# A change to a kernel

A Trainium2 kernel in Tile for eight cores. Each change is traced through the code before it is run; then its result is given, and at the end why.

## The inputs

From the reference program:

~~~python
D_MODEL = 1024
BATCH = 1
SEQ = 512
DEPTH = 2
D_MIX = D_MODEL
HEAD_DIM = 64
RET_HEADS = 4
RET_WIDTH = RET_HEADS * HEAD_DIM
RET_CHUNK = 128
ROPE_BASE = 10000.0
NSA_HEADS = 8
NSA_KV_HEADS = 2
NSA_GROUP = NSA_HEADS // NSA_KV_HEADS
NSA_WIDTH = NSA_HEADS * HEAD_DIM
NSA_KV_WIDTH = NSA_KV_HEADS * HEAD_DIM
CMP_LEN = 32
CMP_STRIDE = 16
SEL_LEN = 64
N_SELECT = 16
WINDOW = 512
NSA_QBLOCK = 64
N_BRANCH = 3
FORCE_SCORE = 1.0e4
LRU_WIDTH = D_MIX - RET_WIDTH - NSA_WIDTH
LRU_BLOCKS = 4
LRU_BLOCK_DIM = LRU_WIDTH // LRU_BLOCKS
CONV_WIDTH = 4
LRU_C = 8.0
DEEPNORM_ALPHA = (2.0 * DEPTH) ** 0.25
DEEPNORM_BETA = (8.0 * DEPTH) ** -0.25
LN_EPS = 1e-5
IN_SIZES = (RET_WIDTH,) * 4 + (NSA_WIDTH,) + (NSA_KV_WIDTH,) * 6 + (NSA_WIDTH, NSA_HEADS * N_BRANCH, LRU_WIDTH, LRU_WIDTH)
D_IN = sum(IN_SIZES)
IN_SPLIT_POINTS = tuple(int(v) for v in np.cumsum(IN_SIZES)[:-1])
kernel_name = "hybrid_retention_nsa_rglru_deepnorm"
_drawn_inputs = setup_float32
def setup_float32(seed: int = 0) -> dict:
    key = jax.random.key(0)
    ks = jax.random.split(key, 16)
    f32 = jnp.float32
    x = jax.random.normal(ks[0], (BATCH, SEQ, D_MODEL), f32)
    w_in = jax.random.normal(ks[1], (DEPTH, D_MODEL, D_IN), f32) * D_MODEL ** -0.5
    w_out = jax.random.normal(ks[2], (DEPTH, D_MIX, D_MODEL), f32) * (D_MIX ** -0.5) * DEEPNORM_BETA
    ln_g = 1.0 + 0.02 * jax.random.normal(ks[3], (DEPTH, D_MODEL), f32)
    ln_b = 0.02 * jax.random.normal(ks[4], (DEPTH, D_MODEL), f32)
    nsa_cmp_pos = 0.1 * jax.random.normal(ks[5], (DEPTH, 2, CMP_LEN, HEAD_DIM), f32)
    nsa_cmp_w = jax.random.normal(ks[6], (DEPTH, 2, CMP_LEN * HEAD_DIM, HEAD_DIM), f32) * (CMP_LEN * HEAD_DIM) ** -0.5
    lru_conv_w = jax.random.normal(ks[7], (DEPTH, CONV_WIDTH, LRU_WIDTH), f32) * CONV_WIDTH ** -0.5
    lru_conv_b = 0.02 * jax.random.normal(ks[8], (DEPTH, LRU_WIDTH), f32)
    lru_w_a = jax.random.normal(ks[9], (DEPTH, LRU_BLOCKS, LRU_BLOCK_DIM, LRU_BLOCK_DIM), f32) * LRU_BLOCK_DIM ** -0.5
    lru_b_a = 0.02 * jax.random.normal(ks[10], (DEPTH, LRU_WIDTH), f32)
    lru_w_x = jax.random.normal(ks[11], (DEPTH, LRU_BLOCKS, LRU_BLOCK_DIM, LRU_BLOCK_DIM), f32) * LRU_BLOCK_DIM ** -0.5
    lru_b_x = 0.02 * jax.random.normal(ks[12], (DEPTH, LRU_WIDTH), f32)
    u = jax.random.uniform(ks[13], (DEPTH, LRU_WIDTH), f32, minval=0.9, maxval=0.999)
    a0 = u ** (1.0 / LRU_C)
    lru_lambda = jnp.log(a0) - jnp.log1p(-a0)
    return {"x": x, "w_in": w_in, "w_out": w_out, "ln_g": ln_g, "ln_b": ln_b,
            "nsa_cmp_pos": nsa_cmp_pos, "nsa_cmp_w": nsa_cmp_w,
            "lru_conv_w": lru_conv_w, "lru_conv_b": lru_conv_b,
            "lru_w_a": lru_w_a, "lru_b_a": lru_b_a, "lru_w_x": lru_w_x, "lru_b_x": lru_b_x,
            "lru_lambda": lru_lambda}
def setup_float32(seed=0):
    import zlib
    import numpy as np
    out = dict(_drawn_inputs(seed))
    spreads = {}
    factors = {'nsa_cmp_pos': 4.876, 'lru_conv_b': 4.288, 'lru_b_a': 64.0, 'lru_b_x': 64.0}
    for name, (base, spread) in spreads.items():
        noise = np.random.default_rng([zlib.crc32(name.encode()), seed]).standard_normal(out[name].shape)
        drawn = base * np.exp(spread * noise) if base else spread * noise
        out[name] = __import__('jax').numpy.asarray(drawn.astype(out[name].dtype))
    for name, factor in factors.items():
        out[name] = (out[name] * factor).astype(out[name].dtype)
    return out
def setup_inputs():
    return {k: jnp.asarray(v).astype(jnp.bfloat16) for k, v in setup_float32(0).items()}
~~~

## The kernel

This version passes the check below.

~~~python
import numpy as np
import ml_dtypes
from concourse import mybir, bass
from concourse.libnrt import ArmIdentity
from concourse.kernels.custom_comms.operand import get_peer_info
BF = mybir.dt.bfloat16
F32 = mybir.dt.float32
ACT = mybir.ActivationFunctionType
OP = mybir.AluOpType
AX = mybir.AxisListType
G8 = [list(range(8))]
ET = mybir.EngineType
NARM = 512
ALPHA = 4.0 ** 0.25
NEG = float(np.asarray(-1e30, ml_dtypes.bfloat16))
C_RQ, C_RK, C_RV, C_GL, C_LG, C_NG, C_RG, C_NQ, C_LX, C_KV, C_END = 0, 192, 384, 448, 451, 512, 576, 640, 704, 768, 896
R_BA, R_BX, R_LAM, R_CB, R_CW, R_G, R_B = 0, 2, 4, 6, 8, 12, 28
def input_shard_spec():
    return {}
def _bf(a):
    return np.ascontiguousarray(a.astype(np.float32)).astype(ml_dtypes.bfloat16)
def _consts():
    c = {}
    q = np.arange(128)[:, None]
    k = np.arange(128)[None, :]
    ident = np.eye(128)
    mask = np.where(k > q, NEG, 0.0)
    mm = np.tile(np.eye(64), (2, 2))
    ones = np.ones((128, 128))
    c["ident"] = _bf(ident)
    t = np.arange(512).reshape(4, 128)
    n = np.arange(128)
    cm = np.where((16 * n[None, None, :] + 31 > t[:, :, None]) | (n[None, None, :] > 30), NEG, 0.0)
    c["cm"] = _bf(np.concatenate([np.stack([mm, ones, ones / 1024, ident * ALPHA], 1), cm.transpose(1, 0, 2)], 1))
    inv = 1.0 / (10000.0 ** (np.arange(32) / 32.0))
    pos = np.arange(512)
    ang = pos[None, :] * inv[:, None]
    cos, sin = np.cos(ang), np.sin(ang)
    base = np.concatenate([cos, cos, -sin, sin], 0)
    kt, qt = [], []
    for h in range(4):
        lg = np.log(1.0 - 2.0 ** (-5.0 - h))
        kt.append(base * np.exp(-pos * lg)[None, :] * 0.125)
        qf = base * np.exp(pos * lg)[None, :]
        for hf in range(2):
            qt.append(qf.reshape(128, 8, 64)[:, :, 32 * hf:32 * hf + 32].reshape(128, 256))
    sel = np.zeros((2, 128, 32))
    for d in range(128):
        sel[(d % 64) // 32, d, d % 32] = 1
    blob = []
    for p in range(8):
        ql = (64 * np.arange(2)[:, None] + 32 * (p % 2) + np.arange(32)[None, :]).reshape(-1)
        rmask = (np.arange(128)[:, None] <= ql[None, :]) * 1.0
        g0 = np.full((128, 1), 1.0 if p < 4 else 0.0)
        gs = np.zeros((128, 64))
        gs[64 * (p // 4) + np.arange(64), np.arange(64)] = 1
        rowm = (np.arange(128)[:, None] >= 31) * 1.0
        blob.append(np.concatenate([kt[p // 2], qt[p], rmask, sel[p % 2], g0, 1.0 - g0, rowm, rowm, gs, mask], 1))
    c["blob"] = _bf(np.stack(blob))
    return c
def kernel(tc, ins, outs):
    nc = tc.nc
    out = outs[0]
    cn = {k: nc.inline_tensor(v, name="k_" + k) for k, v in _consts().items()}
    V, A, T, P, S = nc.vector, nc.scalar, nc.tensor, nc.gpsimd, nc.sync
    pid = S.partition_id()
    rh = pid // 2
    hf = pid % 2
    ppid = P.partition_id()
    prh = ppid // 2
    phf = ppid % 2
    vpid = V.partition_id()
    vh = vpid % 2
    apid = A.partition_id()
    ag = apid // 4
    tpid = T.partition_id()
    th = tpid % 2
    with tc.sbuf_pool(name="cst", bufs=1) as cp, tc.sbuf_pool(name="wts", bufs=1) as wp, \
            tc.sbuf_pool(name="act", bufs=1) as ap, tc.sbuf_pool(name="tmp", bufs=1) as tp, \
            tc.psum_pool(name="ps", bufs=8) as pp:
        def psum(shape, dt=F32):
            return pp.tile(shape, dt, tag="ps", name="ps")
        idt = cp.tile([128, 128], BF, name="idt")
        S.dma_start(out=idt[:], in_=cn["ident"][:])
        ident = idt[:]
        xn = cp.tile([128, 4, 1024], BF, name="xn")
        for i in range(4):
            S.dma_start(out=xn[:, i, :], in_=ins["x"][0, 128 * i:128 * i + 128, :])
        prow = cp.tile([64, 128], BF, name="prow")
        V.memset(prow[:], 0.0)
        wz = ap.tile([128, 512], BF, name="wz")
        V.memset(wz[:], 0.0)
        wy = ap.tile([1, 4], BF, name="wy")
        V.memset(wy[:, bass.ds(vh, 1)], 0.0)
        A.copy(wy[:, bass.ds(2 + ag, 1)], wz[0:1, 0:1])
        PR = ap.tile([128, 4, 256], BF, name="PR")
        V.memset(PR[:], 0.0)
        Yr = ap.tile([128, 2, 128], BF, name="Yr")
        V.memset(Yr[:], 0.0)
        On = ap.tile([128, 3, 4, 128], BF, name="On")
        V.memset(On[:], 0.0)
        KVx = [ap.tile([128, 34, 16], BF, name=f"KVx{l}") for l in range(2)]
        posr = cp.tile([64, 128], BF, name="posr")
        for r, nm in ((R_BA, "lru_b_a"), (R_BX, "lru_b_x"), (R_LAM, "lru_lambda")):
            P.dma_start(out=prow[r:r + 2, :].rearrange("l (c e) -> l c e", c=4),
                        in_=ins[nm][:, bass.ds(ppid * 32, 32)].unsqueeze(1).to_broadcast([2, 4, 32]))
        P.dma_start(out=prow[R_CB:R_CB + 2, 64:128], in_=ins["lru_conv_b"][:, bass.ds(prh * 64, 64)])
        P.dma_start(out=prow[R_CW:R_CW + 4, :].rearrange("q (h c) -> q h c", h=2),
                    in_=ins["lru_conv_w"][:, :, bass.ds(prh * 64, 64)].rearrange("l (q h) c -> (l q) h c", h=2))
        P.dma_start(out=prow[R_G:R_G + 16, :], in_=ins["ln_g"][:].rearrange("l (k p) -> (l k) p", p=128))
        P.dma_start(out=prow[R_B:R_B + 16, :], in_=ins["ln_b"][:].rearrange("l (k p) -> (l k) p", p=128))
        for j in range(2):
            for l in range(2):
                P.dma_start(out=posr[32 * l:32 * l + 32, 64 * j:64 * j + 64], in_=ins["nsa_cmp_pos"][l, j])
        W, WO, CW = [], [], []
        for l in range(2):
            W.append(wp.tile([128, 8, C_END], BF, name=f"W{l}"))
            WO.append(wp.tile([128, 8, 1024], BF, name=f"WO{l}"))
            CW.append(wp.tile([128, 32, 64], BF, name=f"CW{l}"))
        def seg(l, dst, off, n, ks=slice(0, 8)):
            S.dma_start(out=W[l][:, ks, dst:dst + n],
                        in_=ins["w_in"][l, :, off].rearrange("(k p) c -> p k c", p=128)[:, ks, :])
        def load_w1(l, mid=None):
            for h in range(2):
                seg(l, C_KV, bass.ds(pid * 128 + 1536, 128), 128, slice(4 * h, 4 * h + 4))
            seg(l, C_NQ, bass.ds(pid * 64 + 1024, 64), 64)
            seg(l, C_LX, bass.ds(rh * 64 + 2840, 64), 64)
            seg(l, C_RK, bass.ds(rh * 64 + 256, 64), 64)
            if mid:
                mid()
        def load_w1b(l):
            seg(l, C_RQ, bass.ds(rh * 64, 64), 64)
            seg(l, C_LG, bass.ds(pid * 32 + 3096, 32), 32)
        def load_w2(l):
            seg(l, C_RV, bass.ds(rh * 64 + 512, 64), 64)
            seg(l, C_GL, bass.ds(pid * 3 + 2816, 3), 3)
            seg(l, C_NG, bass.ds(pid * 64 + 2304, 64), 64)
            seg(l, C_RG, bass.ds(rh * 64 + 768, 64), 64)
        def swap(l, b, E):
            E.tensor_copy(W[l][:, :, b + 64:b + 96], W[l][:, :, b + 32:b + 64])
            E.tensor_copy(W[l][:, :, b + 96:b + 128], W[l][:, :, b:b + 32])
        def load_cw(l):
            for j in range(2):
                S.dma_start(out=CW[l][64 * j:64 * j + 64, :, :],
                            in_=ins["nsa_cmp_w"][l, j].rearrange("(l d) e -> d l e", d=64))
        def load_wo(l):
            wo = ins["w_out"]
            S.dma_start(out=WO[l][0:64], in_=wo[l, 256:768, :].rearrange("(t p) c -> p t c", p=64))
            S.dma_start(out=WO[l][64:96], in_=wo[l, 768:1024, :].rearrange("(t p) c -> p t c", p=32))
            for f in range(2):
                S.dma_start(out=WO[l][96:128, 4 * f:4 * f + 4, :],
                            in_=wo[l, 0:256, :].rearrange("(t f p) c -> f p t c", p=32, f=2)[f])
        blob = cp.tile([128, 1060], BF, name="blob")
        ktab, qtab, rmask, sel = blob[:, 0:512], blob[:, 512:768], blob[:, 768:832], blob[:, 832:864]
        gse = blob[:, 868:932]
        maskS = blob[:, 932:1060]
        wbr = cp.tile([64, 2, 2, 32], BF, name="wbr")
        def load_mid():
            S.dma_start(out=blob[:], in_=cn["blob"][bass.ds(pid, 1)].rearrange("o p f -> (o p) f"))
            for j, nm in enumerate(("lru_w_a", "lru_w_x")):
                S.dma_start(out=wbr[:, j, :, :],
                            in_=ins[nm][:, bass.ds(rh, 1), :, bass.ds(hf * 32, 32)].rearrange("l o d e -> (o d) l e"))
        load_w1(0, load_mid)
        cm = cp.tile([128, 8, 128], BF, name="cm")
        mm, ones, onesm, identa = (cm[:, i, :] for i in range(4))
        cmask = cm[:, 4:8, :]
        XT = [ap.tile([128, 8, 512], BF, name=f"XT{l}") for l in range(2)]
        pw = psum([128, 512])
        for _ in range(2):
            T.matmul(pw[:, 0:256], wz[:, 0:128], wz[:, bass.ds(th * 32, 256)], start=True, stop=True)
            T.matmul(pw[:], wz[:, 0:128], wz[:], start=True, stop=True)
        for i in range(4):
            ps = psum([128, 8, 128], BF)
            for k in range(8):
                T.transpose(ps[:, k, :], xn[:, i, 128 * k:128 * k + 128], ident)
            (V.tensor_copy, A.copy)[i % 2](XT[0][:, :, 128 * i:128 * i + 128], ps[:])
        zer = ap.tile([128, 128], F32, name="zer")
        P.memset(zer[:], 0.0)
        st0 = {}
        gsel = cp.tile([128, 4], F32, name="gsel")
        def prep_a():
            ptp = psum([128, 64], BF)
            T.transpose(ptp[:], prow[:], ident[0:64, 0:64])
            pf = cp.tile([128, 64], F32, name="pf")
            V.tensor_copy(pf[:], ptp[:])
            hb = cp.tile([128, 4], F32, name="hb")
            V.tensor_scalar(hb[:], pf[:, 0:4], 0.5, None, OP.mult)
            lam = pf[:, R_LAM:R_LAM + 2]
            sp = cp.tile([128, 3, 2], F32, name="sp")
            A.activation(sp[:, 0, :], lam, ACT.Abs)
            A.activation(sp[:, 0, :], sp[:, 0, :], ACT.Exp, scale=-1.0)
            A.activation(sp[:, 0, :], sp[:, 0, :], ACT.Ln, bias=1.0)
            A.activation(sp[:, 2, :], sp[:, 0, :], ACT.Tanh)
            V.tensor_scalar(sp[:, 1, :], lam, -1.0, 0.0, OP.mult, OP.max)
            eps4 = cp.tile([128, 2], F32, name="eps4")
            P.memset(eps4[:], -0.5)
            wb = cp.tile([128, 2, 96], BF, name="wb")
            for h in range(2):
                P.tensor_copy(wb[64 * h:64 * h + 64, :, 0:64].rearrange("p l (j c) -> p l j c", j=2), wbr[:].rearrange("p j l c -> p l j c"))
            P.tensor_copy(wb[:, :, 64:96], sel.unsqueeze(1).to_broadcast([128, 2, 32]))
            WB = [wb[:, l, :] for l in range(2)]
            LWs, ZCB = [], []
            for l in range(2):
                lw = cp.tile([128, 2, 96], BF, name=f"lw{l}")
                zcb = cp.tile([128, 128], BF, name=f"zcb{l}")
                LWs.append(lw)
                ZCB.append(zcb)
            GT = cp.tile([128, 2, 2, 8], F32, name="GT")
            P.tensor_copy(GT[:], pf[:, R_G:R_G + 32].rearrange("p (j l k) -> p l j k", j=2, l=2))
            cs = cp.tile([128, 2], F32, name="cs")
            st0.update(hb=hb, cs=cs, eps4=eps4, WB=WB, LWs=LWs, ZCB=ZCB, GT=GT, pf=pf, sp=sp)
        def prep_lw(l):
            for pr in range(2):
                c = R_CW + 2 * l + 1 - pr
                V.tensor_scalar(st0["LWs"][l][:, pr, :], st0["WB"][l], st0["pf"][:, c:c + 1], None, OP.mult)
            V.tensor_scalar(st0["ZCB"][l][:], zer[:], st0["pf"][:, R_CB + l:R_CB + l + 1], None, OP.add)
        def prep_cs():
            sp = st0["sp"]
            V.tensor_tensor(sp[:, 1, :], sp[:, 0, :], sp[:, 1, :], OP.add)
            V.tensor_scalar(st0["cs"][:], sp[:, 1, :], -4.0, None, OP.mult)
        def prep_pos():
            ptq = psum([128, 64], BF)
            T.transpose(ptq[:], posr[:], ident[0:64, 0:64])
            for l in range(2):
                V.tensor_copy(KVx[l][:, 0:34:33, :], ptq[:, 32 * l:32 * l + 32].rearrange("p (a b) -> p a b", a=2))
        Qg = ap.tile([128, 512], BF, name="Qg")
        LX = ap.tile([128, 516], BF, name="LX")
        P.memset(LX[:, 0:4], 0.0)
        Vt = ap.tile([128, 3, 4, 65], BF, name="Vt")
        P.memset(Vt[:, :, :, 64:65], 1.0)
        VC = ap.tile([128, 65], BF, name="VC")
        P.memset(VC[:], 0.0)
        P.memset(VC[:, 64:65], 1.0)
        KC = ap.tile([128, 128], BF, name="KC")
        P.memset(KC[:], 0.0)
        VCT = ap.tile([64, 128], BF, name="VCT")
        P.memset(VCT[:], 0.0)
        scr = XT[0][:, 0, :]
        dum = cp.tile([128, 3], F32, name="dum")
        V.memset(dum[:], 1.0)
        def preload(f):
            A.activation(dum[:, 2:3], dum[:, 0:1], f)
        resid = None
        def warm(n, rhs):
            ps = psum([128, 512])
            for _ in range(n):
                T.matmul(ps[:], ident, rhs, start=True, stop=True)
        def layer(l, resid):
            xt = XT[l]
            w = W[l]
            psA, psB = psum([128, 256]), psum([128, 256])
            psq = psum([128, 512])
            def kvh(ps, k, t):
                T.matmul(ps[:], w[:, k, C_KV:C_KV + 128], xt[:, k, 256 * t:256 * t + 256], start=(k == 0), stop=(k == 7))
            def full(ps, c, ks=range(8)):
                for k in ks:
                    T.matmul(ps[:], w[:, k, c:c + 128], xt[:, k, :], start=(k == 0), stop=(k == 7))
            if l == 0:
                swap(0, C_RK, V)
            k1 = 4 if l == 0 else 6
            for k in range(k1):
                kvh(psA, k, 0)
                kvh(psB, k, 1)
            for k in range(k1, 8):
                kvh(psA, k, 0)
            for k in range(k1, 8):
                kvh(psB, k, 1)
            mine = [tp.tile([128, 256], BF, name=f"mine{t}") for t in range(2)]
            for t, ps in enumerate((psA, psB)):
                A.copy(mine[t][:], ps[:])
            KV = ap.tile([128, 8, 512], BF, name=f"KV{l}")
            with tc.collective(replica_groups=G8, shared_outs=[KV[:]], sems=2) as cc:
                for t in range(2):
                    cc.remote_dma_broadcast_einops(KV[:, :, 256 * t:256 * t + 256], mine[t][:], remote_sem=cc.sems[t], repeat="R p f -> S p R f")
                for t in range(2):
                    cc.wait_inc(cc.sems[t], 16, acquire=[KV[:, :, 256 * t:256 * t + 256]])
            if l == 0:
                V.tensor_copy(cm[0:1, 0, 0:1], mine[0][0:1, 0:1])
                S.dma_start(out=cm[:], in_=cn["cm"][:])
                load_w1b(0)
                load_cw(0)
                load_w2(0)
                load_wo(0)
                load_w1(1)
                load_w1b(1)
                for b in (C_RK, C_RQ):
                    swap(1, b, P)
            else:
                V.tensor_copy(WO[1][0:1, 0, 0:1], mine[1][0:1, 0:1])
                load_wo(1)
            full(psq, C_NQ)
            QL = tp.tile([128, 512], BF, name="QL")
            A.copy(QL[:], psq[:])
            if l == 0:
                prep_a()
                V.tensor_copy(gsel[:], blob[:, 864:868])
            V.tensor_copy(LX[0:64, 4:516], QL[64:128, :])
            V.tensor_copy(LX[64:128, 3:515], QL[64:128, :])
            V.tensor_scalar(Qg[0:64, :], QL[0:64, :], gsel[0:64, 0:1], 0.125, OP.mult, OP.mult)
            V.tensor_scalar(Qg[64:128, :], QL[0:64, :], gsel[0:64, 1:2], 0.125, OP.mult, OP.mult)
            hb, cs, eps4, WB, LWs, ZCB, GT = (st0[k] for k in ("hb", "cs", "eps4", "WB", "LWs", "ZCB", "GT"))
            psk2 = psum([128, 512])
            full(psk2, C_RK)
            if l == 0:
                prep_lw(0)
            Kr = tp.tile([128, 512], BF, name="Kr")
            V.tensor_tensor(Kr[:], psk2[:], ktab, OP.mult)
            if l == 0:
                prep_pos()
            Qr0 = tp.tile([128, 256], BF, name="Qr0")
            Qr = tp.tile([128, 256], BF, name="Qr")
            def rq():
                psq2 = psum([128, 256])
                for k in range(8):
                    T.matmul(psq2[:], w[:, k, C_RQ:C_RQ + 128],
                             xt[:, k, :].rearrange("p (r c) -> p r c", c=64)[:, :, bass.ds(th * 32, 32)], start=(k == 0), stop=(k == 7))
                V.tensor_tensor(Qr0[:], psq2[:], qtab, OP.mult)
            pq_ = []
            def rq2():
                pq = psum([128, 256])
                T.matmul(pq[:], mm, Qr0[:], start=True, stop=True)
                pq_.append(pq)
            tr, ti, tg, aa, tl, a2, uu, gg, ac, beta, hh_, hg = (
                tp.tile([128, 128], F32, name=n) for n in ("tr", "ti", "tg", "aa", "tl", "a2", "uu", "gg", "ac", "beta", "hh", "hg"))
            csl = cs[:, l:l + 1]
            def lru_mm():
                pl = psum([128, 3, 128])
                for j in range(3):
                    js = slice(32 * j, 32 * j + 32)
                    for step in range(3):
                        for c in range(4):
                            o = pl[32 * c:32 * c + 32, j, :]
                            if step < 2:
                                T.matmul(o, LWs[l][:, step, js], LX[:, 3 - 2 * step + 128 * c:131 - 2 * step + 128 * c],
                                         start=(step == 0), stop=False, tile_position=(0, 32 * c))
                            else:
                                T.matmul(o, WB[l][:, js], ZCB[l][:], start=False, stop=True, tile_position=(0, 32 * c))
                return pl
            def lru_act(pl):
                A.activation(tr[:], pl[:, 0, :], ACT.Tanh, bias=hb[:, l:l + 1], scale=0.5)
                A.activation(ti[:], pl[:, 1, :], ACT.Tanh, bias=hb[:, 2 + l:3 + l], scale=0.5)
                A.activation(aa[:], tr[:], ACT.Exp, scale=csl, bias=csl)
                A.activation(tl[:], tr[:], ACT.Tanh, scale=csl, bias=csl)
                P.tensor_tensor(a2[:], aa[:], aa[:], OP.mult)
                P.tensor_tensor(a2[:], a2[:], tl[:], OP.mult)
                P.tensor_tensor(a2[:], a2[:], tl[:], OP.add)
            def lru_u(pl):
                V.scalar_tensor_tensor(uu[:], ti[:], 1.0, pl[:, 2, :], OP.add, OP.mult)
            def lg_mm():
                plg = psum([128, 128])
                for k in range(8):
                    for c in range(4):
                        T.matmul(plg[32 * c:32 * c + 32, :], w[:, k, C_LG:C_LG + 32], xt[:, k, 128 * c:128 * c + 128],
                                 start=(k == 0), stop=(k == 7), tile_position=(0, 32 * c))
                return plg
            def lru_scan():
                P.tensor_tensor(uu[:], uu[:], beta[:], OP.mult)
                V.tensor_tensor_scan(hh_[:], aa[:], uu[:], 0.0, OP.mult, OP.add)
                for c in (1, 2, 3):
                    carry(c)
                V.scalar_tensor_tensor(hh_[:], ac[:], car[:, 0:1], hh_[:], OP.mult, OP.add)
            def lg_act(plg):
                A.activation(tg[:], plg[:], ACT.Tanh, scale=0.5)
                V.scalar_tensor_tensor(gg[:], tg[:], 1.0, plg[:], OP.add, OP.mult)
                P.tensor_tensor(hg[:], hh_[:], gg[:], OP.mult)
            def lru_beta():
                A.activation(beta[:], a2[:], ACT.Sqrt, scale=-0.0625)
                preload(ACT.Tanh)
            tgg = tp.tile([128, 512], F32, name="tgg")
            ngs = tp.tile([128, 512], F32, name="ngs")
            SG = tp.tile([128, 512], BF, name="SG")
            gt = tp.tile([128, 4, 3], F32, name="gt")
            def ng():
                psg = psum([128, 512])
                full(psg, C_NG, range(4))
                yield psg
                full(psg, C_NG, range(4, 8))
                A.activation(tgg[:], psg[:], ACT.Tanh, scale=0.5)
                A.copy(ngs[:], psg[:])
                yield psg
            def rv_mm():
                pv = psum([128, 4, 67])
                for i in range(4):
                    for k in range(8):
                        T.matmul(pv[:, i, :], xt[:, k, 128 * i:128 * i + 128], w[:, k, C_RV:C_RV + 67], start=(k == 0), stop=(k == 7))
                A.activation(gt[:], pv[:, :, 64:67], ACT.Tanh, scale=0.5)
                A.copy(Vt[:, 2, :, 0:64], pv[:, :, 0:64])
            nm = tp.tile([128, 3, 4], F32, name="nm")
            dm = tp.tile([128, 3, 4, 128], BF, name="dm")
            kslot, vslot = (2, 4), (3, 5)
            def pass1(b, tiles):
                for i in tiles:
                    n = 128 * (i + 1)
                    ps = psum([128, n])
                    T.matmul(ps[:], Qg[:, 128 * i:128 * i + 128], KV[:, kslot[b], 0:n], start=True, stop=False)
                    T.matmul(ps[:, n - 128:n], ident, maskS, start=False, stop=True)
                    V.tensor_reduce(nm[:, b, i:i + 1], ps[:], AX.X, OP.max, negate=True)
                    if b == 0:
                        A.activation(dm[:, b, i, :], ident, ACT.Copy, scale=nm[:, b, i:i + 1])
            def vtrans(b):
                pvt = psum([128, 4, 128], BF)
                for i in range(4):
                    T.transpose(pvt[:, i, :], KV[:, vslot[b], 128 * i:128 * i + 128], ident)
                A.copy(Vt[:, b, :, 0:64], pvt[:, :, bass.ds(ag * 64, 64)])
            kvx = KVx[l]
            cb2 = tp.tile([128, 2], F32, name="cb2")
            def select():
                psc = psum([128, 512])
                for a in range(2):
                    T.matmul(psc[64 * a:64 * a + 64, :], gse, KV[:, a, :], start=True, stop=True, tile_position=(0, 64 * a))
                A.copy(kvx[:, 1:33, :].rearrange("p a b -> p (a b)"), psc[:])
            def compress():
                pb = psum([128, 64])
                T.matmul(pb[:, 0:33], wz[:, 0:128], wz[:, 0:33], start=True, stop=False)
                for j in range(32):
                    hi = j // 16
                    for a in range(2):
                        r = slice(64 * a, 64 * a + 64)
                        T.matmul(pb[r, hi:hi + 32], CW[l][r, j, :], kvx[r, 2 * hi:2 * hi + 32, j % 16], start=False, stop=(j == 31),
                                 tile_position=(64 * a, 64 * a))
                V.tensor_copy(cb2[:], pb[:, 0:33:32])
                for h in range(2):
                    V.tensor_scalar(KC[64 * h:64 * h + 64, 0:31], pb[0:64, 1:32], cb2[0:64, 0:1], cb2[0:64, 1:2], OP.add, OP.add)
                V.tensor_scalar(VCT[:, 0:31], pb[64:128, 1:32], cb2[64:128, 0:1], cb2[64:128, 1:2], OP.add, OP.add)
            def pass1c():
                ps = psum([128, 4, 32])
                T.matmul(ps[:], ident, cmask[:, :, 0:32], start=True, stop=False)
                for i in range(4):
                    T.matmul(ps[:, i, :], Qg[:, 128 * i:128 * i + 128], KC[:, 0:32], start=False, stop=(i == 3))
                V.tensor_reduce(nm[:, 2, :], ps[:], AX.X, OP.max, negate=True)
            def dmx(b):
                for i in range(4):
                    V.tensor_scalar(dm[:, b, i, :], ident, nm[:, b, i:i + 1], None, OP.mult)
            def vcprep():
                pvt = psum([128, 64], BF)
                T.transpose(pvt[:], VCT[:], ident[0:64, 0:64])
                V.tensor_copy(VC[:, 0:64], pvt[:])
            PT = [tp.tile([128, 4, 512], BF, name=f"PT{b}") for b in range(2)]
            PC = tp.tile([128, 512], BF, name="PC")
            def scores2(b, kts):
                for kt in kts:
                    n = 512 - 128 * kt
                    ps = psum([128, n])
                    T.matmul(ps[:], KV[:, kslot[b], 128 * kt:128 * kt + 128], Qg[:, 128 * kt:512], start=True, stop=False)
                    T.matmul(ps[:, 0:128], maskS, ident, start=False, stop=False)
                    T.matmul(ps[:], ones, dm[:, b, kt:4, :], start=False, stop=True)
                    A.activation(PT[b][:, kt, 128 * kt:512], ps[:], ACT.Exp)
            def scoresc():
                ps = psum([128, 512])
                T.matmul(ps[:], KC[:], Qg[:], start=True, stop=False)
                for i in range(4):
                    T.matmul(ps[:, 128 * i:128 * i + 128], cmask[:, i, :], ident, start=False, stop=False)
                T.matmul(ps[:], ones, dm[:, 2, :, :], start=False, stop=True)
                A.activation(PC[:], ps[:], ACT.Exp)
            def av(b, o, i, o_i):
                for kt in range(i + 1):
                    T.matmul(o[:, o_i, :], PT[b][:, kt, 128 * i:128 * i + 128], Vt[:, b, kt, :], start=(kt == 0), stop=(kt == i))
            rs = tp.tile([128, 3, 4], F32, name="rs")
            co = tp.tile([128, 3, 4], F32, name="co")
            def combine(b, *parts):
                gi = (1, 2, 0)[b]
                sl = [(po, slice(i0, i0 + n), n) for po, i0, n in parts]
                for po, ii, n in sl:
                    V.reciprocal(rs[:, b, ii], po[:, :, 64])
                for po, ii, n in sl:
                    V.tensor_tensor(co[:, b, ii], gt[:, ii, gi], rs[:, b, ii], OP.mult)
                for po, ii, n in sl:
                    V.tensor_tensor(On[:, b, ii, 0:64], po[:, :, 0:64], co[:, b, ii].unsqueeze(2).to_broadcast([128, n, 64]), OP.mult)
            def gates():
                V.tensor_scalar(gt[:], gt[:], 1.0, None, OP.add)
                V.tensor_scalar(gt[:, 0, 0:1], gt[:, 0, 0:1], gsel[:, 2:3], None, OP.mult)
            def trans(b, h, first=False, last=False):
                for i in (2 * h, 2 * h + 1):
                    j = i - 2 * h
                    T.matmul(pt[h][:, 128 * j:128 * j + 128], On[:, b, i, :], ident, start=first and j == 0, stop=last and j == 1)
            def ret_scores():
                for kt in range(4):
                    n = 256 - 64 * kt
                    ps = psum([128, n])
                    T.matmul(ps[:], Kr[:, 128 * kt:128 * kt + 128], Qr[:, 64 * kt:256], start=True, stop=True)
                    V.tensor_tensor(PR[:, kt, 64 * kt:64 * kt + 64], ps[:, 0:64], rmask, OP.mult)
                    if kt < 3:
                        A.copy(PR[:, kt, 64 * kt + 64:256], ps[:, 64:n])
            car = tp.tile([128, 1], F32, name="car")
            P.memset(car[0:32, :], 0.0)
            st = tp.tile([128, 2, 6], F32, name="st")
            mv = tp.tile([128, 2, 2], F32, name="mv")
            ve = tp.tile([128, 2], F32, name="ve")
            rr = tp.tile([128, 2], F32, name="rr")
            mr = tp.tile([128, 2], F32, name="mr")
            def carry(c):
                o, i_ = slice(32 * c, 32 * c + 32), slice(32 * c - 32, 32 * c)
                V.scalar_tensor_tensor(car[o, :], ac[i_, 127:128], car[i_, 0:1], hh_[i_, 127:128], OP.mult, OP.add)
            def silu_gate(psg):
                P.tensor_tensor(tgg[:], tgg[:], ngs[:], OP.mult)
                P.tensor_tensor(SG[:], tgg[:], ngs[:], OP.add)
            if l == 1:
                rq()
            select()
            pass1(0, (3, 2, 1, 0))
            if l == 0:
                prep_cs()
            pl = lru_mm()
            lru_act(pl)
            pass1(1, (3, 2, 1, 0))
            if l == 0:
                swap(0, C_RQ, V)
            lru_u(pl)
            dmx(1)
            V.tensor_tensor_scan(ac[:], aa[:], zer[:], 1.0, OP.mult, OP.add)
            if l == 1:
                rq2()
            scores2(0, (3, 2, 1, 0))
            if l == 1:
                A.copy(Qr[:], pq_[0][:])
            lru_beta()
            if l == 0:
                rq()
            compress()
            ngg = ng()
            psg = next(ngg)
            pass1c()
            if l == 0:
                rq2()
                A.copy(Qr[:], pq_[0][:])
            next(ngg)
            P.tensor_tensor(dm[:, 2, :, :], ident.unsqueeze(1).to_broadcast([128, 4, 128]),
                            nm[:, 2, :].unsqueeze(2).to_broadcast([128, 4, 128]), OP.mult)
            ret_scores()
            vtrans(0)
            vcprep()
            lru_scan()
            silu_gate(psg)
            rv_mm()
            gates()
            scoresc()
            plg = lg_mm()
            lg_act(plg)
            vtrans(1)
            pr = psum([128, 2, 64])
            for a in range(2):
                for kt in range(2 * a + 2):
                    T.matmul(pr[:, a, :], PR[:, kt, 128 * a:128 * a + 128], Vt[:, 2, kt, 0:64], start=(kt == 0), stop=(kt == 2 * a + 1))
            o_s = psum([128, 4, 65])
            for i in range(4):
                av(0, o_s, i, i)
            V.bn_stats(st[:, 0, :], pr[:, 0, :])
            V.bn_stats(st[:, 1, :], pr[:, 1, :])
            V.bn_aggr(mv[:, 0, :], st[:, 0, :])
            V.bn_aggr(mv[:, 1, :], st[:, 1, :])
            V.tensor_scalar(ve[:], mv[:, :, 1], 4.0, 4e-5, OP.mult, OP.add)
            P.tensor_tensor(rr[:], ve[:], eps4[:], OP.pow)
            combine(0, (o_s, 0, 4))
            scores2(1, (0, 1))
            Y = ap.tile([128, 8, 64], BF, name=f"Y{l}")
            def wpart(h):
                o = psum([128, 2, 65])
                av(1, o, 2 * h, 0)
                av(1, o, 2 * h + 1, 1)
                return o
            def cpart():
                o_c = psum([128, 4, 65])
                for i in range(4):
                    T.matmul(o_c[:, i, :], PC[:, 128 * i:128 * i + 128], VC[:], start=True, stop=True)
                return o_c
            def yout(h):
                V.scalar_tensor_tensor(Y[0:64, 4 * h:4 * h + 4, :].rearrange("p a b -> p (a b)"), pt[h][0:64, :], 0.25,
                                       SG[0:64, 256 * h:256 * h + 256], OP.mult, OP.mult)
            def retout():
                for f in range(2):
                    o = slice(64 + 32 * f, 96 + 32 * f)
                    V.tensor_tensor(Y[96:128, :, 32 * f:32 * f + 32], pt2[o, :, :].rearrange("p a (r j) -> p (a r) j", j=32),
                                    SG[o, :].rearrange("p (r c) -> p r c", c=64)[:, :, bass.ds(vh * 32, 32)], OP.mult)
            o_c = cpart()
            V.scalar_tensor_tensor(mr[:], mv[:, :, 0], -1.0, rr[:], OP.mult, OP.mult)
            combine(2, (o_c, 0, 4))
            scores2(1, (2, 3))
            o_w0 = wpart(0)
            pt = [psum([128, 256]) for _ in range(2)]
            for h in range(2):
                trans(0, h, first=True)
            o_w1 = wpart(1)
            for a in range(2):
                A.activation(Yr[:, a, 64:128], pr[:, a, :], ACT.Identity, scale=rr[:, a:a + 1], bias=mr[:, a:a + 1])
            pt2 = psum([128, 2, 128], BF)
            for a in range(2):
                T.transpose(pt2[:, a, :], Yr[:, a, :], ident)
            for h in range(2):
                trans(2, h)
            for c in range(4):
                A.copy(Y[64:96, 2 * c:2 * c + 2, :].rearrange("p a b -> p (a b)"), hg[32 * c:32 * c + 32, :])
            preload(ACT.Abs_reciprocal_sqrt)
            combine(1, (o_w0, 0, 2), (o_w1, 2, 2))
            trans(1, 0, last=True)
            trans(1, 1, last=True)
            retout()
            yout(0)
            yout(1)
            if l == 0:
                V.tensor_copy(W[1][0:1, 0, C_RV:C_RV + 1], Y[0:1, 7, 63:64])
                load_w2(1)
                load_cw(1)
            YR = ap.tile([128, 8, 64], BF, name=f"YR{l}")
            with tc.collective(replica_groups=G8, shared_outs=[YR[:]], sems=1) as cc:
                (recv,) = cc.sems
                cc.remote_dma_broadcast_einops(
                    YR[96:128].rearrange("p a b -> p (a b)").rearrange("p (f r j) -> p f r j", f=2, r=8),
                    Y[96:128].rearrange("p s (f j) -> p s f j", f=2),
                    remote_sem=recv, rearrange="R p S f j -> S p f R j")
                cc.remote_dma_broadcast_einops(YR[0:96], Y[0:96], remote_sem=recv, rearrange="R p S f -> S p R f")
                cc.wait_inc(recv, 32, acquire=[YR[:]])
            warm(5, scr)
            pz = [psum([128, 2, 64]) for _ in range(4)]
            res = XT[0][:, :, bass.ds(tpid * 64, 64)] if l == 0 else resid[:]
            zb = tp.tile([128, 8, 2, 64], BF, name="zb")
            pst = [psum([128, 64]) for _ in range(2)]
            for q in range(4):
                T.matmul(pz[q][:], identa, res[:, 2 * q:2 * q + 2, :], start=True, stop=False)
            def stats(q, j):
                for k in (2 * q, 2 * q + 1):
                    T.matmul(pst[j][:], onesm, zb[:, k, j, :], start=(k == 0), stop=(k == 7))
            for q in range(4):
                qs = slice(2 * q, 2 * q + 2)
                for f in range(2):
                    c = 256 * q + 128 * f
                    for t in range(8):
                        T.matmul(pz[q][:, f, :], WO[l][:, t, c:c + 128], YR[:, t, :], start=False, stop=(t == 7 and f == 1))
                V.tensor_copy(zb[:, qs, 0, :], pz[q][:])
                A.activation(zb[:, qs, 1, :], zb[:, qs, 0, :], ACT.Square)
                if q > 0:
                    stats(q - 1, 0)
                if q > 1:
                    stats(q - 2, 1)
            stats(3, 0)
            stats(2, 1)
            stats(3, 1)
            zc = tp.tile([128, 8, 64], F32, name="zc")
            b3 = lambda t, n: t.unsqueeze(1).to_broadcast([128, n, 64])
            xo = ap.tile([128, 8, 64], BF, name=f"xo{l}")
            zg = tp.tile([128, 8, 64], F32, name="zg")
            hs = [slice(4 * h, 4 * h + 4) for h in range(2)]
            def zcq(q):
                V.tensor_tensor(zc[:, 2 * q:2 * q + 2, :], pz[q][:], b3(mu[:], 2), OP.subtract)
            def zgp(a, b):
                V.tensor_tensor(zg[:, a:b, :], zc[:, a:b, :], b3(rstd[:], b - a), OP.mult)
            m2 = tp.tile([128, 64], F32, name="m2")
            mu = tp.tile([128, 64], F32, name="mu")
            var = tp.tile([128, 64], F32, name="var")
            rstd = tp.tile([128, 64], F32, name="rstd")
            V.tensor_copy(mu[:], pst[0][:])
            V.tensor_tensor(m2[:], mu[:], mu[:], OP.mult)
            V.tensor_copy(dum[:, 1:2], pst[1][:, 0:1])
            V.scalar_tensor_tensor(var[:], pst[1][:], 1e-5, m2[:], OP.add, OP.subtract)
            zcq(0)
            zcq(1)
            A.activation(rstd[:], var[:], ACT.Abs_reciprocal_sqrt)
            def xpiece(a, b):
                for k in range(a, b):
                    if k % 2 == 0:
                        A.activation(xo[:, k, :], zg[:, k, :], ACT.Identity, bias=GT[:, l, 1, k:k + 1], scale=GT[:, l, 0, k:k + 1])
                    else:
                        V.tensor_scalar(xo[:, k, :], zg[:, k, :], GT[:, l, 0, k:k + 1], GT[:, l, 1, k:k + 1], OP.mult, OP.add)
            pcs = ((0, 2), (2, 6), (6, 8)) if l == 0 else ((0, 2), (2, 4), (4, 6), (6, 8))
            if l == 0:
                zgp(0, 2)
                zcq(2)
                xpiece(0, 2)
                zgp(2, 6)
                zcq(3)
                xpiece(2, 6)
                zgp(6, 8)
                xpiece(6, 8)
            if l == 0:
                preload(ACT.Tanh)
                prep_lw(1)
                warm(13, scr)
                xd = XT[1][:].rearrange("p k (r f) -> p k r f", f=64)
                with tc.collective(replica_groups=G8, shared_outs=[XT[1][:]], sems=3) as cc:
                    for n, (a, b) in enumerate(pcs):
                        cc.remote_dma_broadcast_einops(xd[:, a:b], xo[:, a:b], remote_sem=cc.sems[n], repeat="R p k f -> S p k R f")
                    for n, (a, b) in enumerate(pcs):
                        cc.wait_inc(cc.sems[n], 16, acquire=[XT[1][:, a:b, :]])
            else:
                cores = {(k.node_id_4, k.logical): k for k in (ArmIdentity(i, n=NARM) for i in range(NARM))}
                xf = ap.tile([64, 1024], BF, name="xf")
                xa = WO[0][0:64].rearrange("p (h r) f -> p h (r f)", h=4).rearrange("p h (r f) -> p h r f", f=256)
                with tc.collective(replica_groups=G8, shared_outs=[xa], sems=4) as cc:
                    pfs = [None] * 4
                    def tpiece(n):
                        pfs[n] = psum([64, 2, 128], BF)
                        for i in range(2):
                            T.transpose(pfs[n][:, i, :], xo[:, 2 * n + i, :], ident)
                    def spiece(n):
                        cols = slice(256 * n, 256 * n + 256)
                        A.copy(xf[:, cols], pfs[n][:].rearrange("p a b -> p (a b)"))
                    for n in range(4):
                        zgp(2 * n, 2 * n + 2)
                        if n < 2:
                            zcq(n + 2)
                        xpiece(2 * n, 2 * n + 2)
                        tpiece(n)
                        if n:
                            spiece(n - 1)
                    spiece(3)
                    for arm in tc.SwitchCoreId([ET.Pool, ET.SP], n=NARM):
                        r = arm.logical % 8
                        to = cores[arm.node_id_4, arm.logical - r]
                        if r:
                            peer = get_peer_info(arm.pa, to.pa)
                            for n in range(4):
                                cc.remote_dma(xa[:, n, r, :], xf[:, 256 * n:256 * n + 256], remote_sem=cc.sems[n],
                                              pid=peer.peer_pid, routing_id=peer.peer_routing_id, dma_engine_mask=peer.peer_dma_mask)
                        else:
                            cc.wait_entry_barrier(synchronizes=[])
                            inc = sum(bin(get_peer_info(cores[arm.node_id_4, arm.logical + q].pa, arm.pa).peer_dma_mask).count("1")
                                      for q in range(1, 8))
                            for n in range(4):
                                cc.wait_inc(cc.sems[n], inc, acquire=[xa[:, n]])
                            rows = out[0].rearrange("(r p) (h f) -> h p r f", p=64, h=4)
                            for n in range(3):
                                S.dma_start(out=rows[n][:, 1:8], in_=xa[:, n, 1:8])
                            S.dma_start(out=out[0][0:64, :], in_=xf[:])
                            S.dma_start(out=rows[3][:, 1:8], in_=xa[:, 3, 1:8])
            return xo
        with tc.manual_schedule(engines={ET.PE, ET.Activation, ET.DVE, ET.SP}):
            for l in range(2):
                resid = layer(l, resid)
~~~

## The check

Each version is built for the chip and then run in the instruction-level simulator with its race detector on. The run must end, and the outputs must be finite and agree with the reference within bounds. A version can fail by a data race, a semaphore race, a deadlock, NaN or inf, wrong values, a read of memory that it has not written, or a refusal by the build. The simulator fills memory that was never written with NaN and refuses most reads of bytes that still belong to an earlier tile. Tile gives a tile its slot at its first write; tiles of one tag take their slots in the order in which the code first writes them, while other ready work may be reordered; a deadlock over slots is found when the kernel is built.

## Change 1, to the kernel above

~~~diff
--- before.py
+++ after.py
@@ -233,8 +233,10 @@
         P.memset(VC[:, 64:65], 1.0)
         KC = ap.tile([128, 128], BF, name="KC")
         P.memset(KC[:], 0.0)
-        VCT = ap.tile([64, 128], BF, name="VCT")
+        VCT = ap.tile([64, 4, 32], BF, name="VCT")
         P.memset(VCT[:], 0.0)
+        half = ap.tile([128, 128], F32, name="half")
+        P.memset(half[:], 0.5)
         scr = XT[0][:, 0, :]
         dum = cp.tile([128, 3], F32, name="dum")
         V.memset(dum[:], 1.0)
@@ -364,8 +366,8 @@
                 V.scalar_tensor_tensor(gg[:], tg[:], 1.0, plg[:], OP.add, OP.mult)
                 P.tensor_tensor(hg[:], hh_[:], gg[:], OP.mult)
             def lru_beta():
-                A.activation(beta[:], a2[:], ACT.Sqrt, scale=-0.0625)
-                preload(ACT.Tanh)
+                P.tensor_scalar(a2[:], a2[:], -0.0625, None, OP.mult)
+                P.tensor_tensor(beta[:], a2[:], half[:], OP.pow)
             tgg = tp.tile([128, 512], F32, name="tgg")
             ngs = tp.tile([128, 512], F32, name="ngs")
             SG = tp.tile([128, 512], BF, name="SG")
@@ -386,7 +388,11 @@
                 A.activation(gt[:], pv[:, :, 64:67], ACT.Tanh, scale=0.5)
                 A.copy(Vt[:, 2, :, 0:64], pv[:, :, 0:64])
             nm = tp.tile([128, 3, 4], F32, name="nm")
-            dm = tp.tile([128, 3, 4, 128], BF, name="dm")
+            PQ = [tp.tile([128, 4, 512], BF, name=f"PQ{b}") for b in range(2)]
+            PT = [tp.tile([128, 4, 512], BF, name=f"PT{b}") for b in range(2)]
+            EC = tp.tile([128, 4, 32], BF, name="EC")
+            sc = tp.tile([128, 4, 32], F32, name="sc")
+            PC = tp.tile([128, 128], BF, name="PC")
             kslot, vslot = (2, 4), (3, 5)
             def pass1(b, tiles):
                 for i in tiles:
@@ -395,8 +401,13 @@
                     T.matmul(ps[:], Qg[:, 128 * i:128 * i + 128], KV[:, kslot[b], 0:n], start=True, stop=False)
                     T.matmul(ps[:, n - 128:n], ident, maskS, start=False, stop=True)
                     V.tensor_reduce(nm[:, b, i:i + 1], ps[:], AX.X, OP.max, negate=True)
-                    if b == 0:
-                        A.activation(dm[:, b, i, :], ident, ACT.Copy, scale=nm[:, b, i:i + 1])
+                    A.activation(PQ[b][:, i, 0:n], ps[:], ACT.Exp, bias=nm[:, b, i:i + 1])
+            def ptrans(b, tiles):
+                for i in tiles:
+                    pst_ = psum([128, i + 1, 128], BF)
+                    for kt in range(i + 1):
+                        T.transpose(pst_[:, kt, :], PQ[b][:, i, 128 * kt:128 * kt + 128], ident)
+                    (A.copy if i == 3 else V.tensor_copy)(PT[b][:, 0:i + 1, 128 * i:128 * i + 128], pst_[:])
             def vtrans(b):
                 pvt = psum([128, 4, 128], BF)
                 for i in range(4):
@@ -421,37 +432,23 @@
                 V.tensor_copy(cb2[:], pb[:, 0:33:32])
                 for h in range(2):
                     V.tensor_scalar(KC[64 * h:64 * h + 64, 0:31], pb[0:64, 1:32], cb2[0:64, 0:1], cb2[0:64, 1:2], OP.add, OP.add)
-                V.tensor_scalar(VCT[:, 0:31], pb[64:128, 1:32], cb2[64:128, 0:1], cb2[64:128, 1:2], OP.add, OP.add)
+                V.tensor_scalar(VCT[:, :, 0:31], pb[64:128, 1:32].unsqueeze(1).to_broadcast([64, 4, 31]), cb2[64:128, 0:1], cb2[64:128, 1:2], OP.add, OP.add)
             def pass1c():
                 ps = psum([128, 4, 32])
                 T.matmul(ps[:], ident, cmask[:, :, 0:32], start=True, stop=False)
                 for i in range(4):
                     T.matmul(ps[:, i, :], Qg[:, 128 * i:128 * i + 128], KC[:, 0:32], start=False, stop=(i == 3))
                 V.tensor_reduce(nm[:, 2, :], ps[:], AX.X, OP.max, negate=True)
-            def dmx(b):
-                for i in range(4):
-                    V.tensor_scalar(dm[:, b, i, :], ident, nm[:, b, i:i + 1], None, OP.mult)
+                V.tensor_tensor(sc[:], ps[:], nm[:, 2, :].unsqueeze(2).to_broadcast([128, 4, 32]), OP.add)
+                A.activation(EC[:], sc[:], ACT.Exp)
             def vcprep():
                 pvt = psum([128, 64], BF)
-                T.transpose(pvt[:], VCT[:], ident[0:64, 0:64])
+                T.transpose(pvt[:], VCT[:].rearrange("p a b -> p (a b)"), ident[0:64, 0:64])
                 V.tensor_copy(VC[:, 0:64], pvt[:])
-            PT = [tp.tile([128, 4, 512], BF, name=f"PT{b}") for b in range(2)]
-            PC = tp.tile([128, 512], BF, name="PC")
-            def scores2(b, kts):
-                for kt in kts:
-                    n = 512 - 128 * kt
-                    ps = psum([128, n])
-                    T.matmul(ps[:], KV[:, kslot[b], 128 * kt:128 * kt + 128], Qg[:, 128 * kt:512], start=True, stop=False)
-                    T.matmul(ps[:, 0:128], maskS, ident, start=False, stop=False)
-                    T.matmul(ps[:], ones, dm[:, b, kt:4, :], start=False, stop=True)
-                    A.activation(PT[b][:, kt, 128 * kt:512], ps[:], ACT.Exp)
-            def scoresc():
-                ps = psum([128, 512])
-                T.matmul(ps[:], KC[:], Qg[:], start=True, stop=False)
-                for i in range(4):
-                    T.matmul(ps[:, 128 * i:128 * i + 128], cmask[:, i, :], ident, start=False, stop=False)
-                T.matmul(ps[:], ones, dm[:, 2, :, :], start=False, stop=True)
-                A.activation(PC[:], ps[:], ACT.Exp)
+            def ctrans():
+                ps = psum([128, 128], BF)
+                T.transpose(ps[:], EC[:].rearrange("p a b -> p (a b)"), ident)
+                V.tensor_copy(PC[:], ps[:])
             def av(b, o, i, o_i):
                 for kt in range(i + 1):
                     T.matmul(o[:, o_i, :], PT[b][:, kt, 128 * i:128 * i + 128], Vt[:, b, kt, :], start=(kt == 0), stop=(kt == i))
@@ -506,11 +503,10 @@
             if l == 0:
                 swap(0, C_RQ, V)
             lru_u(pl)
-            dmx(1)
             V.tensor_tensor_scan(ac[:], aa[:], zer[:], 1.0, OP.mult, OP.add)
             if l == 1:
                 rq2()
-            scores2(0, (3, 2, 1, 0))
+            ptrans(0, (3, 2, 1, 0))
             if l == 1:
                 A.copy(Qr[:], pq_[0][:])
             lru_beta()
@@ -524,8 +520,7 @@
                 rq2()
                 A.copy(Qr[:], pq_[0][:])
             next(ngg)
-            P.tensor_tensor(dm[:, 2, :, :], ident.unsqueeze(1).to_broadcast([128, 4, 128]),
-                            nm[:, 2, :].unsqueeze(2).to_broadcast([128, 4, 128]), OP.mult)
+            ptrans(1, (3, 2, 1, 0))
             ret_scores()
             vtrans(0)
             vcprep()
@@ -533,7 +528,7 @@
             silu_gate(psg)
             rv_mm()
             gates()
-            scoresc()
+            ctrans()
             plg = lg_mm()
             lg_act(plg)
             vtrans(1)
@@ -551,7 +546,6 @@
             V.tensor_scalar(ve[:], mv[:, :, 1], 4.0, 4e-5, OP.mult, OP.add)
             P.tensor_tensor(rr[:], ve[:], eps4[:], OP.pow)
             combine(0, (o_s, 0, 4))
-            scores2(1, (0, 1))
             Y = ap.tile([128, 8, 64], BF, name=f"Y{l}")
             def wpart(h):
                 o = psum([128, 2, 65])
@@ -561,7 +555,8 @@
             def cpart():
                 o_c = psum([128, 4, 65])
                 for i in range(4):
-                    T.matmul(o_c[:, i, :], PC[:, 128 * i:128 * i + 128], VC[:], start=True, stop=True)
+                    T.matmul(o_c[:, i, :], PC[32 * i:32 * i + 32, :], VC[32 * i:32 * i + 32, :], start=True, stop=True,
+                             tile_position=(32 * i, 0))
                 return o_c
             def yout(h):
                 V.scalar_tensor_tensor(Y[0:64, 4 * h:4 * h + 4, :].rearrange("p a b -> p (a b)"), pt[h][0:64, :], 0.25,
@@ -574,7 +569,6 @@
             o_c = cpart()
             V.scalar_tensor_tensor(mr[:], mv[:, :, 0], -1.0, rr[:], OP.mult, OP.mult)
             combine(2, (o_c, 0, 4))
-            scores2(1, (2, 3))
             o_w0 = wpart(0)
             pt = [psum([128, 256]) for _ in range(2)]
             for h in range(2):
~~~

### Trace

1. The diff in order.
- `VCT` goes from [64,128] to [64,4,32] (same 256 B). New `half` [128,128] F32 is set to 0.5 by Pool.
- `lru_beta`: the Sqrt on ScalarE becomes a Pool scale of `a2` by -0.0625 and a Pool `pow` with `half`. `preload(ACT.Tanh)` goes.
- `dm` goes; `PQ0/1`, `EC`, `sc` come in; `PC` shrinks to [128,128]; `PT` moves up.
- `pass1` writes `PQ[b]` by Exp with bias `nm`; new `ptrans` transposes it through tag "ps" into `PT[b]`.
- `compress` writes `VCT` as four broadcast copies; `pass1c` adds `sc` and `EC`; `vcprep` flattens `VCT`.
- `dmx`, `scores2`, `scoresc` and their calls go; `ctrans` makes `PC`.
- `cpart` uses 32-row slices with `tile_position=(32 * i, 0)`.

2. Space. `PQ` adds 8192 B, `EC` 256, `sc` 512, `half` 512; `dm` frees 3072 and `PC` 768. Net growth is 5632 B per partition. The large tiles come to roughly 16 KiB in cst, 68 in wts, 52 in act and 34 in tmp before the change, so about 175 KiB against about 208. It fits.

3. Pool `pow`: can the base be negative and give NaN? `aa = exp(x)` and `tl = tanh(x)`, with `x = csl*tr + csl`, `csl` negative and `tr >= -1`, so x <= 0. The three Pool lines give `a2 = tl*(1+aa^2)`, which is <= 0, so times -0.0625 it is >= 0 or a signed zero. A zero to the power 0.5 is 0. The operands are all SBUF, as Pool requires. `half` is written before layer 0. `lru_scan` reads `beta` on Pool after that, with a dependency through the tile. The removed `preload` only wrote `dum[:, 2:3]`, which no line reads. Closed.

4. `pass1`, first trip i=3: n=512, `ps` fills one 2 KiB bank, start on the first matmul, mask added on columns 384:512. `nm` is minus the row maximum, then Exp with that bias writes `PQ[b][:, 3, 0:512]`. Middle i=1: n=256, columns 0:256. Last i=0: n=128, the mask covers all of it. `ident.T @ maskS` gives NEG where k > q, in row-q layout, so future keys exponentiate to 0. ScalarE may read PSUM and write bf16 to SBUF.

5. `ptrans`: does it read unwritten `PQ`? For tile i it reads columns 128*kt to 128*kt+128 for kt = 0..i, exactly 0:n. It writes `PT[b][:, 0:i+1, 128*i:128*i+128]`. `av` reads `PT[b][:, kt, 128*i:...]` for kt in 0..i, the same set. The PSUM tile is at most [128,4,128] bf16, 1024 B, and these bf16 transposes do not accumulate. The copies are even, unit-step reads. Both `ptrans` calls precede the first `av` of their branch: `ptrans(0)` before `o_s`, `ptrans(1)` before `wpart`. Nothing missing here.

6. Compressed values. `VCT` is zeroed by Pool; each of four 32-column blocks gets columns 0:31, so column 31 stays 0. After the transpose, `VC` row 32*i+n holds value n, and column 64 is 1 from its memset. `sc = ps + nm` has one PSUM operand, legal for VectorE. At t < 31 every entry is about -1e30, so `sc` is 0 and `EC` is 1: finite, and `gsel[:, 2:3]` zeroes that gate. Column n=31 is masked, so it exponentiates to 0 for the other rows. `ctrans` puts tile i's 32 keys at partitions 32*i, queries on columns. `PC[32i:32i+32, :].T @ VC[32i:32i+32, :]` is the right product. The values hold.

7. Slots and order of "ps": removing the score tiles lowers the number held. At the tail `pr`, `o_w0`, two `pt`, `o_w1`, `pt2` are held, with `o_c` released by `combine(2, ...)`: at most seven of eight. Around `ng`, `psg` is held while `pass1c` and `rq2` take others; few. Each new producer stands before its reader in the listed order: Exp before `ptrans`, `EC` before `ctrans`. No cycle of waits appears.

8. `cpart`. `o_c = psum([128, 4, 65])` is 4*65*4 = 1040 B, one bank. Three of the four matmuls are:
- i=0: rows 0–31, output all 128 partitions, columns 0:65;
- i=1: rows 32–63, same partitions, columns 65:130;
- i=3: rows 96–127, same partitions, columns 195:260.
Question: may they overlap in the array? Their K of 32 puts them in four distinct row groups. The Trainium skill's TensorE page states that matmuls in different row groups run concurrently, starting about 4 ns apart. Program order is therefore not exclusion here: i=0 can still be writing when i=1 writes.

9. Does anything separate them? No instruction or wait stands between the four in the loop, and they share one tile. Tile orders two TensorE instructions by queue order only, with row tiles as the stated exception, for which the advice is to give each row tile its own PSUM tile. The skill's PSUM page says that different row tiles cannot access one bank at the same time, that software must synchronise them, and that two such writes in one bank and quadrant raise the collision error. Disjoint columns do not help, since the conflict goes by bank and quadrant. All four quadrants are shared here.

10. Is `compress` the same pattern? There `tile_position=(64 * a, 64 * a)` also changes row tile in one bank, but it writes `pb[r, ...]` with partitions 0–63 and 64–127: different quadrants, which may be accessed together. `select` uses all 128 rows. So the layout in `cpart` is new to this kernel. In the old `cpart`, K=128 used all row groups in every matmul.

11. Weighing. The softmax rewrite, `pow` and the replicated `VCT` close on values, coverage and space. What remains is `cpart`: four row tiles writing the same bank and quadrants back to back, with nothing ordering their completion, in both layers. It depends on no rare schedule. The forecast is a PSUM bank conflict reported as a race.

Verdict before the run: it fails with a data race (chance of passing: 10 in 100).

### Result

The version failed with a data race.

~~~text
concourse.bass_interp.WorkerRaceCondition: Worker process crashed during simulation: 1 (exit code 1), 2 (exit code 1), 3 (exit code 1), 4 (exit code 1), 5 (exit code 1), 6 (exit code 1), 7 (exit code 1), 8 (exit code 1)
Worker 1 raised bass_rust.PsumBankConflict: PSUM bank conflict (core 0): PE WRITE(ps_767) and the earlier PE WRITE(ps_767) both use PSUM bank 6, partitions 0-31, and nothing orders them: the earlier instruction is PE instruction #652 and engine PE is only synchronized with PE instructions through #546. PSUM collision: two Tensor Engine matmuls from different row tiles (stationary operands at SBUF partitions 0 and 32, tiling mode 32x128) write the same PSUM bank quadrant (partitions 0-127 and 0-127) without ordering. The PE array runs different row tiles of one tiling mode concurrently; on trn2 [cut]
Prior Instruction I-768 :  PE Matmult out=[dt.float32@ps_767_set:[[260, 128], [1, 65]]] in=[dt.bfloat16@VC_225_set:[[65, 32], [1, 65]], dt.bfloat16@PC_379_set:[[128, 32], [1, 128]]] start_tensor_calc=True stop_tensor_calc=True tile_size=(32, 128) tile_position=(0, 0) ldweights=False  layer=timed_kernel
Current Instruction I-769 :  PE Matmult out=[dt.float32@ps_767_set+65:[[260, 128], [1, 65]]] in=[dt.bfloat16@VC_225_set+2080:[[65, 32], [1, 65]], dt.bfloat16@PC_379_set+4096:[[128, 32], [1, 128]]] start_tensor_calc=True stop_tensor_calc=True tile_size=(32, 128) tile_position=(32, 0) ldweights=False  layer=timed_kernel
Prior Instruction Traceback:
File "kernel.py", line 721, in kernel
resid = layer(l, resid)
File "kernel.py", line 569, in layer
o_c = cpart()
File "kernel.py", line 558, in cpart
T.matmul(o_c[:, i, :], PC[32 * i:32 * i + 32, :], VC[32 * i:32 * i + 32, :], start=True, stop=True,
~~~

## Trying a fix

Step 9 found it: I-768 and I-769, row tiles 0 and 32 of cpart, write ps_767 in bank 6 unordered. The repair gives each row tile its own PSUM tile and hands combine(2, ...) four parts; compress, separate by quadrant, needs nothing.

~~~diff
--- before.py
+++ after.py
@@ -554,7 +554,7 @@
                 return o
             def cpart():
-                o_c = psum([128, 4, 65])
+                o_c = [psum([128, 1, 65]) for _ in range(4)]
                 for i in range(4):
-                    T.matmul(o_c[:, i, :], PC[32 * i:32 * i + 32, :], VC[32 * i:32 * i + 32, :], start=True, stop=True,
+                    T.matmul(o_c[i][:, 0, :], PC[32 * i:32 * i + 32, :], VC[32 * i:32 * i + 32, :], start=True, stop=True,
                              tile_position=(32 * i, 0))
                 return o_c
@@ -569,5 +569,5 @@
             o_c = cpart()
             V.scalar_tensor_tensor(mr[:], mv[:, :, 0], -1.0, rr[:], OP.mult, OP.mult)
-            combine(2, (o_c, 0, 4))
+            combine(2, *((o_c[i], i, 1) for i in range(4)))
             o_w0 = wpart(0)
             pt = [psum([128, 256]) for _ in range(2)]
~~~

Four live tiles occupy four banks, so no two row tiles share one. With pr they take five slots; o_w0 and the two pt tiles make eight. The next tile waits for combine(2, ...), which precedes it and needs only cpart, so no cycle arises. Each one-tile part keeps its gate and On column. The remaining risk is a fault the first stop hid, in the rewritten softmax values or in slots. Chance of passing: 85 in 100.

The patched version passed the check.

The run confirms that four separate tiles end the conflict and that values and slots hold; it was not run on a chip. The patch cures the fault, adds no wait between the row tiles and keeps their overlap possible. It takes three more PSUM tiles, and twelve VectorE instructions in `combine(2, ...)` instead of three. The forecast's "needs only cpart" is false: `co` also reads `gt`, prepared earlier by `gates()`. No other printed place needs mending.

## Why change 1 failed

The deciding rule, in the Trainium skill's PSUM page and in the message, is that two TensorE writes from different row tiles of one tiling mode may not meet in one bank quadrant with nothing but queue order between them. Before the change each matmul here had K=128, hence no row tiles, and queue order was enough.

The fault is not only the simulator's: the same page records a collision error for such writes at four or more fp32 columns per matmul, and each here writes 65.

The trace in hindsight. Steps 8 and 9 decided it. Step 10 rightly separates `compress`, whose two row tiles write partitions 0–63 and 64–127. Step 7 is false in "removing the score tiles lowers the number held": eight `scores2` tiles and one `scoresc` tile go, but eight `ptrans` tiles and one `ctrans` tile come, nine for nine per layer; only the tail is relieved, and there the patched version adds three tiles in `cpart`. It keeps the `pow`, `ptrans`, replicated `VCT`, 32-row products and space growth, so the check accepts the parts of the change that steps 2 to 6 cleared.

To carry over. When a full-height matmul is split into several with `tile_position` rows at 0, 32, 64 and 96, check whether their outputs share a PSUM bank and 32-partition quadrant; disjoint columns and TensorE queue order do not separate them, while another bank, another quadrant or a real wait does.
